# A change to a kernel

A Trainium2 kernel in raw Bass. Each change is traced through the code before it is run; then its result is given, and at the end why.

## The inputs

From the reference program:

~~~python
D_MODEL = 1024
BATCH = 1
SEQ = 256
DEPTH = 2
N_MIXERS = 4
N_MEM = 256
EPS = 1e-6
NEG = -1e30
D_FF = ((8 * D_MODEL // 3 + 255) // 256) * 256
POOL_WINDOWS = (2, 4, 8, 16)
POOL_GROUP = D_MODEL // len(POOL_WINDOWS)
NSA_HEADS = 16
NSA_KV_HEADS = 4
NSA_HEAD_DIM = D_MODEL // NSA_HEADS
NSA_CMP_BLOCK = 32
NSA_CMP_STRIDE = 16
NSA_SEL_BLOCK = 64
NSA_N_SELECT = 16
NSA_WINDOW = 512
NSA_CMP_HIDDEN = 4 * NSA_HEAD_DIM
NSA_Q_BLOCK = 64
NSA_KV_WIDTH = NSA_KV_HEADS * NSA_HEAD_DIM
NSA_FORCE = 1e4
NSA_IN_WIDTH = D_MODEL + 6 * NSA_KV_WIDTH + 3 * NSA_HEADS
GLA_HEADS = 4
GLA_DK = D_MODEL // 2 // GLA_HEADS
GLA_DV = D_MODEL // GLA_HEADS
GLA_GATE_RANK = 16
GLA_TAU = 16.0
GLA_CHUNK = 64
GLA_IN_WIDTH = 2 * GLA_HEADS * GLA_DK + 2 * GLA_HEADS * GLA_DV + GLA_GATE_RANK
CONV_WIDTH = 31
XATTN_HEADS = 4
XATTN_HEAD_DIM = D_MODEL // XATTN_HEADS
F32 = jnp.float32
DEPTH_2 = 1
HEAD_DIM = 64
DIFF_HEADS = 4
DIFF_V_DIM = 2 * HEAD_DIM
DSA_HEADS = 4
DSA_LATENT = 128
def setup_inputs(seed=0):
    out = dict(first_inputs(seed))
    for name, value in second_inputs(seed + 1).items():
        if name != "x":
            out[name + "_2"] = value
    return out
def setup_inputs(seed=0):
    import zlib
    import numpy as np
    out = dict(_drawn_inputs(seed))
    spreads = {}
    factors = {'ffn1_norm': 3.989,
     'mix_norm': 3.039,
     'xattn_norm': 8.0,
     'mem_norm': 8.0,
     'ffn2_norm': 5.268,
     'pool_b': 2.711,
     'norm_mix_2': 4.531,
     'gate_b_2': 8.0,
     'diff_lambda_2': 6.101,
     'diff_subln_2': 8.0,
     'dsa_kv_norm_2': 8.0,
     'norm_mlp_2': 3.582}
    for name, (base, spread) in spreads.items():
        noise = np.random.default_rng([zlib.crc32(name.encode()), seed]).standard_normal(out[name].shape)
        drawn = base * np.exp(spread * noise) if base else spread * noise
        out[name] = __import__('jax').numpy.asarray(drawn.astype(out[name].dtype))
    for name, factor in factors.items():
        out[name] = (out[name] * factor).astype(out[name].dtype)
    return out
~~~

## The kernel

This version passes the check below. Parts that the changes do not touch are left out, as marked.

~~~python
import math
from contextlib import ExitStack
import numpy as np
import concourse.bass as bass
from concourse import mybir
F32 = mybir.dt.float32
F32R = mybir.dt.float32r
ALU = mybir.AluOpType
ACT = mybir.ActivationFunctionType
AX = mybir.AxisListType.X
P = 128
D = 1024
S = 256
T = S // P
KD = D // P
# ... lines 16 to 19 left out
BIG = 3.0e38
SLOTS = 4
SLAB = 2048
NSA_H, NSA_G, NSA_R, NSA_DH = 16, 4, 4, 64
N_CMP, CMP_BLOCK, CMP_STRIDE, CMP_HID = 15, 32, 16, 256
COLS = dict(aq=0, ak=512, av=1024, bq=1536, bkv=2048, biq=2176, bik=2432, biw=2464,
            cq=2472, ck=2728, cv=2984, g=3240)
N_BUCKETS, MAX_DISTANCE = 32, 128
# ... lines 28 to 30 left out
C_IDENT, C_FLIP, C_CAUSAL, C_CMP, C_VIS = 0, 128, 256, 512, 544
C_HOT, C_BAND, C_END = 546, 930, 930 + 4 * 384
def constant_table():
# ... lines 34 to 45 left out
    half = N_BUCKETS // 2
# ... lines 47 to 52 left out
    for w, win in enumerate(POOL_WINDOWS):
        for tile, to in ((0, np.arange(S)), (1, np.arange(P, S))):
# ... lines 55 to 58 left out
            at = C_BAND + 384 * w + 256 * tile
# ... lines 60 to 73 left out
def build(nc, A, out, upto=None):
    ds = bass.ds
    with ExitStack() as ctx:
        def sb(name, shape, dt=F32):
            return ctx.enter_context(nc.sbuf_tensor(name, shape, dt))
        def sem(name):
            return ctx.enter_context(nc.semaphore(name))
# ... lines 81 to 85 left out
        aT_hi = sb("aT_hi", [P, KD, S], F32R)
        aT_lo = sb("aT_lo", [P, KD, S], F32R)
# ... lines 88 to 91 left out
        cst = sb("cst", [P, C_HOT])
        area = sb("area", [P, 14000])
        zero = sb("zero", [P, 512], F32R)
        small = sb("small", [P, 64])
        ps = ctx.enter_context(nc.psum_tensor("ps", [P, 8, 512], F32))
        ident = cst[:, C_IDENT:C_IDENT + 128]
        ssq, var, rstd = small[:, 0:2], small[:, 2:4], small[:, 4:6]
        minus_half = small[:, 6:8]
        nmx, den, rec = small[:, 8:14], small[:, 14:20], small[:, 20:26]
        landed = [sem(f"landed{s}") for s in range(SLOTS)]
        hi_ready = [sem(f"hi_ready{s}") for s in range(SLOTS)]
        lo_ready = [sem(f"lo_ready{s}") for s in range(SLOTS)]
        consumed = [sem(f"consumed{s}") for s in range(SLOTS)]
        stage_act, stage_dve = sem("stage_act"), sem("stage_dve")
        x_in, mem_in, const_in, gain_in = sem("x_in"), sem("mem_in"), sem("const_in"), [sem(f"gain_in{b}") for b in range(2)]
        zero_made, mix_in = sem("zero_made"), sem("mix_in")
        squared, rstd_made, rows_normed = sem("squared"), sem("rstd_made"), sem("rows_normed")
        rows_turned, aT_hi_made, aT_made = sem("rows_turned"), sem("aT_hi_made"), sem("aT_made")
        pool_step, act_step, dve_step = sem("pool_step"), sem("act_step"), sem("dve_step")
        act_evac, dve_evac = sem("act_evac"), sem("dve_evac")
        gate_half, silu_made, hid_made = sem("gate_half"), sem("silu_made"), sem("hid_made")
        hid_turned, hT_hi_made, hT_made = sem("hid_turned"), sem("hT_hi_made"), sem("hT_made")
# ... lines 114 to 119 stand in the diff
        ada_in, ada_summed, ones_made = sem("ada_in"), sem("ada_summed"), sem("ones_made")
        hot_in, dist_made, dist_out, skew_in = (sem(n) for n in ("hot_in", "dist_made", "dist_out", "skew_in"))
        lam_summed, row_in, gate_b_in, bias_turned = (sem(n) for n in ("lam_summed", "row_in", "gate_b_in", "bias_turned"))
        summed, powered, index_scored, lat_kept = (sem(n) for n in ("summed", "powered", "index_scored", "lat_kept"))
        branch_done, branch_kept, mask_row = sem("branch_done"), sem("branch_kept"), sem("mask_row")
        stored = sem("stored")
        kT = area[:, 0:2048].rearrange("p (k s) -> p k s", k=KD)
        vm = area[:, 2048:4096].rearrange("p (t d) -> p t d", t=T)
        qT = area[:, 4096:6144].rearrange("p (k s) -> p k s", k=KD)
        PT = area[:, 6144:8192]
        pool_b = area[:, 6144:7168]
        pool_s = area[:, 7168:8192]
# ... lines 132 to 138 stand in the diff
        vw = area[:, 8704:9216].rearrange("p (t n) -> p t n", t=T)
# ... lines 140 to 146 stand in the diff
        w2v = hsf[:, 656:784].rearrange("p (h n) -> p h n", h=2)
        kcT = xnf[:, 1568:1628]
        vcmp = xnf[0:15, 1628:1884]
        aTf_hi = aT_hi[:, :, :].rearrange("p k s -> p (k s)")
        aTf_lo = aT_lo[:, :, :].rearrange("p k s -> p (k s)")
# ... lines 152 to 167 left out
        bias = area[:, 12816:13840].rearrange("p (h k) -> p h k", h=4)
# ... lines 169 to 561 left out
        def _(act):
            stages, steps, uses, done = Count(), Count(), Uses(), Uses()
            c_sq, c_norm, c_turned, c_ffn, c_turn = Count(), Count(), Count(), Count(), Count()
            units, groups = Count(), Count()
# ... lines 566 to 573 left out
            def split(slot, n=None, doubled=False, transfers=2):
# ... lines 575 to 584 left out
                act.activation(to, of, ACT.Copy).then_inc(hi_ready[slot], 1)
# ... lines 586 to 600 left out
            def turned(banks):
                for b in range(banks):
                    act.wait_ge(rows_turned, c_turned.next())
                    t, k = b // 2, 4 * (b % 2)
                    act.activation(aT_hi[:, k:k + 4, t * P:(t + 1) * P],
                                   ps[:, b, :].rearrange("p (k n) -> p k n", k=4), ACT.Copy).then_inc(aT_hi_made, 1)
            class Act:
                def norm(self, m, mem=False, turn=True, keep=False, modulate=False):
# ... lines 609 to 611 left out
                    src = xn if mem else x
# ... lines 613 to 631 left out
                def ffn(self, w_in, w_out):
# ... lines 633 to 640 left out
                    def second_half(i):
                        act.wait_ge(hid_turned, fb + i + 1)
                        act.activation(hT_hi[:, 0:2, :], ps[:, 6, :], ACT.Copy).then_inc(hT_hi_made, 1)
# ... lines 644 to 655 left out
                def pool(self):
# ... lines 657 to 660 left out
                    for b in range(4):
                        act.wait_ge(rows_turned, c_turned.next())
                        act.activation(aT_hi[:, 2 * b:2 * b + 2, :], ps[:, b, :], ACT.Copy).then_inc(aT_hi_made, 1)
                    done.next(2)
                    leave()
                def query(self, l):
                    enter()
                    chunks(2, lambda c, b: act.activation(qT[:, 4 * c:4 * c + 2, :], ps[:, b, :], ACT.Copy,
                                                          scale=1.0 / 16))
                    leave()
                    next_slabs()
                def cross(self):
                    enter()
# ... lines 674 to 698 stand in the diff
                    out_hi(3)
                    units.next(8)
                    groups.next(4)
                    leave()
# ... lines 703 to 726 left out
                def nsa_compress(self):
                    enter()
                    act.activation(aTf_hi[:, 0:1920], area[:, 9344:11264], ACT.Copy).then_inc(aT_hi_made, 1)
# ... lines 730 to 737 left out
                    act.activation(kcT, ps[:, 2, 0:60], ACT.Copy)
                    act.wait_ge(cmp_made, 2)
                    act.activation(vcmp, ps[0:15, 3, 0:256], ACT.Copy)
                    leave()
                    next_slabs()
# ... lines 743 to 753 stand in the diff
                        gi, t, r = u // 4, u // 4 % 2, u % 4
# ... lines 755 to 773 stand in the diff
                    units.next(32)
                    groups.next(8)
                    leave()
                def ada(self, part):
                    enter()
                    if part == 0:
                        act.wait_ge(dist_made, 1)
                        act.activation(dist_rows, ps[0:12, 6, 0:384], ACT.Copy).then_inc(dist_made, 1)
                        act.wait_ge(lam_summed, 2)
                        act.activation(lam2, lam2, ACT.Exp).then_inc(dist_made, 1)
# ... lines 784 to 795 left out
                def diff_inputs(self):
                    enter()
                    def evac(c, b):
                        if c < 2:
                            return act.activation((aqT, akT)[c][:, 0:2, :], ps[:, b, :], ACT.Copy, scale=(0.125, 1.0)[c])
                        return act.activation(av[:, 0, :], ps[:, b, :], ACT.Copy)
                    chunks(3, evac)
                    leave()
                    next_slabs()
                    enter()
# ... lines 806 to 812 stand in the diff
                                              bias=nmx[:, b + j:b + j + 1], accum_out=den[:, b + j:b + j + 1])
                    last.then_inc(exped, 1)
                def diff(self):
                    enter()
                    def exps(u):
                        w = P * (u % 2 + 1)
                        self.exps(u, ((0, w), (w, w)), units.n + u)
                    def keep(u):
                        w = P * (u % 2 + 1)
                        act.wait_ge(probs_turned, units.n + u + 1)
                        if u >= 2:
                            act.wait_ge(pv_done, groups.n + u - 1)
                        act.activation(PTu[u % 2][:, 0:w], ps[:, 4 + u % 2, 0:w], ACT.Copy).then_inc(probs_kept, 1)
                    def out(u):
                        act.wait_ge(pv_done, groups.n + u + 1)
                        act.activation(oA[:, u % 2, u // 2, :], ps[:, 6 + u % 2, 0:P], ACT.Copy).then_inc(o_hi, 1)
# ... lines 829 to 861 left out
                def latent(self):
                    enter()
                    for t in range(T):
                        act.activation(score_part[:, P * t:P * t + P], kvn[:, t, :], ACT.Square, accum_out=ss8[:, t:t + 1]).then_inc(summed, 1)
# ... lines 866 to 869 left out
                def dsa(self, t):
                    enter()
                    w = P * (t + 1)
                    def keep(u):
                        act.wait_ge(probs_turned, units.n + u + 1)
                        act.activation(PTd[:, u, 0:t + 1, :], ps[:, 2 + u % 2, 0:w].rearrange("p (m q) -> p m q", q=P), ACT.Copy)\
                           .then_inc(probs_kept, 1)
# ... lines 877 to 881 left out
                    act.wait_ge(pv_done, groups.n + 1)
                    act.activation(o_lat, ps[:, 4, :], ACT.Copy).then_inc(lat_kept, 1)
# ... lines 884 to 888 left out
                def moba(self):
# ... lines 890 to 893 left out
                    def exps(u):
                        self.exps(u, ((0, P * (u % 2 + 1)),), units.n + u)
                    def keep(u):
                        w = P * (u % 2 + 1)
                        act.wait_ge(probs_turned, units.n + u + 1)
                        if u >= 2:
                            act.wait_ge(pv_done, groups.n + u - 1)
                        act.activation(PTu[u % 2][:, 0:w], ps[:, 2 + u % 2, 0:w], ACT.Copy).then_inc(probs_kept, 1)
# ... lines 902 to 908 left out
                    act.wait_ge(pv_done, groups.n)
# ... lines 910 to 957 left out
        def _(dve):
            stages, steps, uses, done = Count(), Count(), Uses(), Uses()
            c_norm, c_turned, c_ffn, c_turn = Count(), Count(), Count(), Count()
            units, groups, chunk_no = Count(), Count(), Count()
# ... lines 962 to 968 left out
            def step(ins):
                ins.then_inc(dve_step, 1)
                dve.wait_ge(dve_step, steps.next())
            def split(slot, n=None, doubled=False):
# ... lines 973 to 980 left out
                dve.tensor_tensor(lo, of, hi, ALU.subtract).then_inc(lo_ready[slot], 1)
# ... lines 982 to 994 left out
            def lower(b, dst_hi, dst_lo, src):
                dve.wait_ge(aT_hi_made, c_turned.next())
                dve.tensor_tensor(dst_lo, src, dst_hi, ALU.subtract).then_inc(aT_made, 1)
            class Dve:
                def norm(self, m, mem=False, turn=True, keep=False, modulate=False):
# ... lines 1000 to 1002 left out
                    src = xn if mem else x
# ... lines 1004 to 1013 left out
                    if turn:
                        for b in range(4):
                            t, k = b // 2, 4 * (b % 2)
                            at = (slice(None), slice(k, k + 4), slice(t * P, (t + 1) * P))
# ... lines 1018 to 1028 left out
                def ffn(self, w_in, w_out):
# ... lines 1030 to 1037 left out
                    def second_half(i):
                        dve.wait_ge(hT_hi_made, fb + i + 1)
                        dve.tensor_tensor(hT_lo[:, 0:2, :], ps[:, 6, :].rearrange("p (k n) -> p k n", k=2),
                                          hT_hi[:, 0:2, :], ALU.subtract).then_inc(hT_made, 1)
# ... lines 1042 to 1052 left out
                    for b in range(4):
                        t, c = b // 2, b % 2
                        at = x[:, t, 512 * c:512 * c + 512]
# ... lines 1056 to 1058 left out
                def pool(self):
                    enter()
                    split(2)
                    for b in range(4):
                        at = (slice(None), slice(2 * b, 2 * b + 2), slice(None))
# ... lines 1064 to 1072 left out
                def query(self, l):
                    enter()
                    chunks(2, lambda c, b: dve.tensor_scalar(qT[:, 4 * c + 2:4 * c + 4, :],
                                                             ps[:, b + 1, :].rearrange("p (k n) -> p k n", k=2), 1.0 / 16, None, ALU.mult))
                    leave()
                    next_slabs()
                def cross(self):
                    enter()
# ... lines 1081 to 1104 stand in the diff
                    out_lo(3)
                    units.next(8)
                    groups.next(4)
                    leave()
                def project(self, w, gated=False, behind=False):
                    enter()
                    if gated:
                        for b in range(4):
                            t, k = b // 2, 4 * (b % 2)
                            at = (slice(None), slice(k, k + 4), slice(t * P, (t + 1) * P))
                            lower(b, aT_hi[at], aT_lo[at], ps[:, b, :].rearrange("p (k n) -> p k n", k=4))
                    def evac(c, b):
                        for t in range(T):
                            at = x[:, t, 512 * c:512 * c + 512]
# ... lines 1119 to 1130 left out
                def nsa_inputs(self):
                    enter()
                    def evac(c, b):
# ... lines 1134 to 1136 left out
                        if c in (2, 3):
# ... lines 1138 to 1140 left out
                            for g in range(4):
                                for a in range(2):
                                    half = slice(64 * a, 64 * a + 64)
                                    src = ps[half, b + g // 2, 256 * (g % 2) + a:256 * (g % 2) + a + 255]
# ... lines 1145 to 1167 left out
                        done.next(2 * v)
                        done.next(2 * v + 1)
                    leave()
                    next_slabs()
# ... lines 1172 to 1204 stand in the diff
                            dve.wait_ge(ada_out[c % 2], 16 * (c // 2))
                        dve.wait_ge(ada_landed[s], 32 * (c + 1))
                        acc = ada_acc[c % 2]
                        for r in range(4):
                            w, k = raw[:, 2 + s, 512 * r:512 * r + 512], 4 * s + r
                            if k == 0:
                                last = dve.tensor_scalar(acc, w, condT[:, 0:1], None, ALU.mult)
                            else:
                                last = dve.scalar_tensor_tensor(out=acc, in0=w, scalar=condT[:, k:k + 1], in1=acc,
                                                                op0=ALU.mult, op1=ALU.add)
                            if r < 3:
                                step(last)
# ... lines 1217 to 1226 stand in the diff
                        if u % 4 == 0 and u:
                            out_lo(u // 4 - 1)
                    out_lo(7)
                    units.next(32)
                    groups.next(8)
# ... lines 1232 to 1247 left out
                def gate_inputs(self):
                    enter()
                    dve.wait_ge(gate_b_in, 32)
                    def evac(c, b):
                        at = bgate[:, :, 512 * c:512 * c + 512]
# ... lines 1253 to 1259 left out
                def diff_inputs(self):
# ... lines 1261 to 1271 left out
                    self.keep_bias(0)
                    dve.wait_ge(row_in, 16)
                    dve.tensor_scalar(subln, subln, 1.0 - LAM_INIT, None, ALU.mult)
                    leave()
# ... lines 1276 to 1282 stand in the diff
                            dve.wait_ge(probs_turned, U - 1)
                        for j in range(2):
                            last = dve.tensor_tensor_reduce(Pb[u % 2][:, w * j:w * j + w], ps[:, 2 * (u % 2) + j, 0:w],
                                                            bias[:, h, S - w:S], -1.0, BIG, ALU.add, ALU.min,
# ... lines 1287 to 1293 stand in the diff
                        step(dve.tensor_tensor(rec[:, b + 1:b + 2], rec[:, b + 1:b + 2], neg_lam, ALU.mult))
                        step(dve.tensor_scalar(p1, p1, rec[:, b + 1:b + 2], None, ALU.mult))
                        dve.scalar_tensor_tensor(out=p0, in0=p0, scalar=rec[:, b:b + 1], in1=p1, op0=ALU.mult, op1=ALU.add)\
                           .then_inc(weighed, 1)
                    top(0)
# ... lines 1299 to 1305 left out
                def diff_norm(self):
# ... lines 1307 to 1309 left out
                    dve.tensor_reduce(ss8, sq.rearrange("p (u e) -> p u e", u=8), AX.X, ALU.add).then_inc(summed, 1)
# ... lines 1311 to 1313 left out
                    dve.tensor_tensor(o8, o8, subln.unsqueeze(1).to_broadcast([P, 8, P]), ALU.mult).then_inc(branch_kept, 1)
# ... lines 1315 to 1345 left out
                def select(self, t):
# ... lines 1347 to 1350 left out
                    for h in range(8):
                        src = ps[:, h % 4, w * (h // 4):w * (h // 4) + w]
# ... lines 1353 to 1356 left out
                    for _ in range(TOPK // 8):
                        step(dve.max(top8, wk))
                        step(dve.match_replace(wk, top8, wk, -BIG))
                    dve.tensor_scalar(sel[:, 0:w], wk, -2.0e38, NEG, ALU.is_gt, ALU.mult)
                    leave()
                def dsa(self, t):
# ... lines 1363 to 1369 stand in the diff
                        step(dve.tensor_tensor(pb, bias[:, u, S - w:S], sel[:, 0:w], ALU.add))
                        dve.wait_ge(scored, U + 1)
                        dve.tensor_tensor_reduce(pb, ps[:, u % 2, 0:w], pb, -1.0, BIG, ALU.add, ALU.min,
                                                 nmx[:, b:b + 1]).then_inc(maxed, 1)
                    top(0)
                    for u in range(4):
                        if u + 1 < 4:
                            top(u + 1)
                        self.weigh_one(u, w)
                    units.next(4)
# ... lines 1380 to 1386 stand in the diff
                       .then_inc(weighed, 1)
                def moba(self):
                    enter()
                    self.keep_bias(2)
# ... lines 1391 to 1397 stand in the diff
                        dve.tensor_tensor_reduce(Pb[u % 2][:, 0:w], ps[:, u % 2, 0:w], bias[:, h, S - w:S], -1.0, BIG,
                                                 ALU.add, ALU.min, nmx[:, b:b + 1]).then_inc(maxed, 1)
                    top(0)
                    for u in range(8):
                        if u + 1 < 8:
                            top(u + 1)
# ... lines 1404 to 1407 left out
                def merge(self):
                    enter()
                    dve.wait_ge(aT_hi_made, c_turned.next())
                    dve.tensor_tensor(aTf_lo, yTf, aTf_hi, ALU.subtract).then_inc(aT_made, 1)
# ... lines 1412 to 1461 left out
                def mlp_round(self, i, fb):
                    for t in range(T):
                        dve.wait_ge(silu_made, 2 * (fb + i) + t + 1)
                        dve.tensor_tensor(hs[:, t, :], hs[:, t, :], ps[:, 4 + t, :], ALU.mult).then_inc(hid_made, 1)
                def mlp_turned(self, i, fb):
                    dve.wait_ge(hT_hi_made, fb + i + 1)
                    dve.tensor_tensor(hT_lo[:, :, :], ps[:, 6:8, :].rearrange("p b (k n) -> p (b k) n", k=2), hT_hi[:, :, :],
                                      ALU.subtract).then_inc(hT_made, 1)
# ... lines 1470 to 1476 left out
        def _(pe):
            stages, uses = Count(), Uses()
            c_norm, c_turned, c_ffn = Count(), Count(), Count()
            units, groups, chunk_no = Count(), Count(), Count()
# ... lines 1481 to 1525 left out
            class Pe:
# ... lines 1527 to 1606 left out
                    enter()
                    for c in range(2):
                        chunk(2 * c, 512, turned(bank()))
                def cross(self):
# ... lines 1611 to 1620 stand in the diff
                        U = units.n + u
                        pe.wait_ge(weighed, U + 1)
# ... lines 1623 to 1629 stand in the diff
                        if h >= 2:
# ... lines 1631 to 1644 stand in the diff
                    values(3)
                    units.next(8)
                    groups.next(4)
                def project(self, w, gated=False, behind=False):
# ... lines 1649 to 1666 left out
                def nsa_compress(self):
# ... lines 1668 to 1687 left out
                    for g in range(4):
                        for h in range(2):
                            last = pe.matmul(ps[0:N_CMP, 3, 64 * g:64 * g + 64], hidT[:, 1, h, N_CMP * g:N_CMP * g + N_CMP],
                                             w2v[:, h, :], start=h == 0, stop=h == 1)
                    last.then_inc(cmp_made, 1)
                def nsa_attend(self):
                    enter()
# ... lines 1695 to 1724 stand in the diff
                                    c = P * (j * (t + 1) + m)
# ... lines 1726 to 1736 stand in the diff
                    units.next(32)
                    groups.next(8)
                def ada(self, part):
                    enter()
# ... lines 1741 to 1764 left out
                def turn_probs(self, u, t, b, src=None):
                    U = units.n + u
                    pe.wait_ge(weighed, U + 1)
                    if u >= 2:
                        pe.wait_ge(probs_kept, U - 1)
                    for m in range(t + 1):
                        last = pe.transpose(ps[:, b, P * m:P * m + P], Pb[u % 2][:, P * m:P * m + P], ident)
                    last.then_inc(probs_turned, 1)
                def diff(self):
                    enter()
                    def score(u):
                        h, t = u // 2, u % 2
                        if u >= 2:
                            pe.wait_ge(maxed, units.n + u - 1)
                        for j in range(2):
                            half = slice(64 * j, 64 * j + 64)
                            last = pe.matmul(ps[:, 2 * (u % 2) + j, 0:P * (t + 1)], aqT[half, h, t * P:(t + 1) * P],
                                             akT[half, h, 0:P * (t + 1)], start=True, stop=True)
                        last.then_inc(scored, 1)
                    def values(u):
                        h, t = u // 2, u % 2
                        pe.wait_ge(probs_kept, units.n + u + 1)
                        if u >= 2:
                            pe.wait_ge(o_hi, 16 + u - 1)
# ... lines 1789 to 1791 left out
                        last.then_inc(pv_done, 1)
# ... lines 1793 to 1835 left out
                def dsa(self, t):
                    enter()
                    w = P * (t + 1)
                    def score(u):
                        if u >= 2:
                            pe.wait_ge(maxed, units.n + u - 1)
                        pe.matmul(ps[:, u % 2, 0:w], bqT[:, u, t * P:(t + 1) * P], kvT[:, 0:w], start=True, stop=True)\
                          .then_inc(scored, 1)
# ... lines 1844 to 1859 left out
                def moba(self):
                    self.turn_bias(2)
                    enter()
                    def score(u):
                        h, t = u // 2, u % 2
                        r, w = slice(64 * (h % 2), 64 * (h % 2) + 64), P * (t + 1)
                        if u >= 2:
                            pe.wait_ge(maxed, units.n + u - 1)
                        pe.matmul(ps[:, u % 2, 0:w], cqT[r, h // 2, t * P:(t + 1) * P], ckT[r, h // 2, 0:w],
                                  start=True, stop=True).then_inc(scored, 1)
# ... lines 1870 to 1887 left out
                def merge(self):
                    enter()
                    pe.wait_ge(aT_made, c_turned.next())
                    for br in range(3):
# ... lines 1892 to 1895 left out
                        for c in range(2):
                            for t in range(T):
                                o, tok = ps[:, 4 * (br % 2) + 2 * t + c, :], slice(t * P, (t + 1) * P)
                                n = (4, 2, 2)[br]
                                for k in range(n):
                                    kk = (0, 4, 6)[br] + k
                                    s, at = (c, 512 * k) if br == 0 else (br + 1, 1024 * k + 512 * c)
# ... lines 1903 to 1979 left out
~~~

## The check

Each version is built for the chip and then run in the instruction-level simulator with its race detector on. The run must end, and the outputs must be finite and agree with the reference within bounds. A version can fail by a data race, a semaphore race, a deadlock, NaN or inf, wrong values, a read of memory that it has not written, or a refusal by the build. The simulator fills memory that was never written with NaN and refuses most reads of bytes that still belong to an earlier tile. The race detector takes semaphore waits and drains, with what follows from them, as order. Queue order serves between TensorE's matmuls and transposes, except in the row-tile case below; on another engine it does not order a compute instruction's write after an earlier compute instruction's read, whatever the distance. It also counts as data races, when nothing orders them, two engines on one PSUM bank and 32-partition quadrant, reads included; two matmuls from different row tiles of one tiling mode into one bank and quadrant; and two Pool instructions in which different Q7 cores both read or both write the same 16 partitions, the cores being counted from each operand's start partition. A wait on an engine's compute instruction covers its earlier compute instructions. Most reads of SBUF or PSUM bytes last written under another tensor's name are refused, padding included.

## Change 1, to the kernel above

~~~diff
--- before.py
+++ after.py
@@ -114,6 +114,8 @@
         scored, maxed, exped, weighed = sem("scored"), sem("maxed"), sem("exped"), sem("weighed")
         probs_turned, probs_kept, pv_done = sem("probs_turned"), sem("probs_kept"), sem("pv_done")
         o_hi, o_kept = sem("o_hi"), sem("o_kept")
+        cmp_scored, cmp_centred, cmp_exped, cmp_weighed = (sem(f"cmp_{n}") for n in ("scored", "centred", "exped", "weighed"))
+        cmp_turned, cmp_kept = sem("cmp_turned"), sem("cmp_kept")
         pos_in, pos_made, w2_in, gelu_made, cmp_made = (sem(n) for n in ("pos_in", "pos_made", "w2_in", "gelu_made", "cmp_made"))
         cond_in, cond_made = sem("cond_in"), sem("cond_made")
         ada_landed, ada_used, ada_out = ([sem(f"{n}{b}") for b in range(2)] for n in ("ada_landed", "ada_used", "ada_out"))
@@ -132,7 +134,7 @@
         band = area[:, 8192:8192 + 4 * 384].rearrange("p (w c) -> p w c", w=4)
         xnf = xn[:, :, :].rearrange("p t n -> p (t n)")
         hsf = hs[:, :, :].rearrange("p t n -> p (t n)")
-        Pb = [xnf[:, 528 * b:528 * b + 528] for b in range(2)]
+        Pb = [xnf[:, 512 * b:512 * b + 512] for b in range(3)]
         ksT = area[:, 6144:7168].rearrange("p (g s) -> p g s", g=4)
         kwT = area[:, 7168:8192].rearrange("p (g s) -> p g s", g=4)
         vs = area[:, 8192:8704].rearrange("p (t n) -> p t n", t=T)
@@ -140,7 +142,9 @@
         gates = area[:, 9216:9312].rearrange("p (t n) -> p t n", t=T)
         blk = area[:, 9344:11264].rearrange("p (v j g n) -> p v j g n", v=2, j=16, g=4)
         nsaP = [area[:, 9344 + 2048 * b:11392 + 2048 * b].rearrange("p (r n) -> p r n", r=4) for b in range(2)]
-        nsaPc = [a.rearrange("p (r n) -> p r n", r=4) for a in (area[:, 13440:13952], xnf[:, 1056:1568])]
+        nsaPc = [a.rearrange("p (r n) -> p r n", r=4) for a in (area[:, 13440:13952], hsf[:, 512:1024])]
+        cmpP = hsf[:, 0:512].rearrange("p (t h n) -> p t h n", t=T, h=NSA_H)[:, :, :, 0:N_CMP]
+        cmp_max, cmp_rec = (xnf[:, c:c + 32].rearrange("p (t h) -> p t h", t=T) for c in (1888, 1920))
         pos_rows, posT = hsf[0:32, 0:128], hsf[:, 128:160]
         hidT = hsf[:, 160:400].rearrange("p (v h n) -> p v h n", v=2, h=2)
         w2k = hsf[:, 400:656].rearrange("p (h n) -> p h n", h=2)
@@ -674,25 +678,26 @@
                     def exps(u):
                         U = units.n + u
                         act.wait_ge(maxed, U + 1)
-                        if u >= 2:
-                            act.wait_ge(probs_turned, U - 1)
-                        act.activation(Pb[u % 2][:, 0:S], ps[:, u % 2, 0:S], ACT.Exp, bias=nmx[:, 3 * (u % 2):3 * (u % 2) + 1],
-                                       accum_out=den[:, 3 * (u % 2):3 * (u % 2) + 1]).then_inc(exped, 1)
+                        if u >= 3:
+                            act.wait_ge(probs_turned, U - 2)
+                        act.activation(Pb[u % 3][:, 0:S], ps[:, u % 3, 0:S], ACT.Exp, bias=nmx[:, 2 * (u % 3):2 * (u % 3) + 1],
+                                       accum_out=den[:, 2 * (u % 3):2 * (u % 3) + 1]).then_inc(exped, 1)
                     def keep(u):
                         h, t = u // 2, u % 2
                         act.wait_ge(probs_turned, units.n + u + 1)
                         if h >= 2:
                             act.wait_ge(pv_done, groups.n + h - 1)
                         act.activation(PTc(h)[:, :, t * P:(t + 1) * P],
-                                       ps[:, 2 + u % 2, 0:S].rearrange("p (m q) -> p m q", m=2),
+                                       ps[:, 3 + u % 2, 0:S].rearrange("p (m q) -> p m q", m=2),
                                        ACT.Copy).then_inc(probs_kept, 1)
                     def out_hi(h):
                         act.wait_ge(pv_done, groups.n + h + 1)
-                        act.activation(aT_hi[:, 2 * h:2 * h + 2, :], ps[:, 4 + h % 2, :], ACT.Copy).then_inc(o_hi, 1)
+                        act.activation(aT_hi[:, 2 * h:2 * h + 2, :], ps[:, 6 + h % 2, :], ACT.Copy).then_inc(o_hi, 1)
                     exps(0)
+                    exps(1)
                     for u in range(8):
-                        if u + 1 < 8:
-                            exps(u + 1)
+                        if u + 2 < 8:
+                            exps(u + 2)
                         keep(u)
                         if u % 2 == 0 and u:
                             out_hi(u // 2 - 1)
@@ -743,11 +748,11 @@
                 def nsa_attend(self):
                     enter()
                     def exps(u):
-                        U, t, b = units.n + u, u // 4 % 2, 3 * (u % 2)
+                        U, t, b = units.n + u, u // 4 % 2, 2 * (u % 3)
                         w = P * (t + 1)
                         act.wait_ge(maxed, U + 1)
-                        for j, (c, n) in enumerate(((512, N_CMP), (0, w), (w, w))):
-                            last = act.activation(Pb[u % 2][:, c:c + n], Pb[u % 2][:, c:c + n], ACT.Exp, scale=-1.0,
+                        for j, (c, n) in enumerate(((0, w), (w, w))):
+                            last = act.activation(Pb[u % 3][:, c:c + n], Pb[u % 3][:, c:c + n], ACT.Exp, scale=-1.0,
                                                   bias=nmx[:, b + j:b + j + 1], accum_out=den[:, b + j:b + j + 1])
                         last.then_inc(exped, 1)
                     def keep(u):
@@ -755,19 +760,29 @@
                         act.wait_ge(probs_turned, units.n + u + 1)
                         if gi >= 2:
                             act.wait_ge(pv_done, groups.n + gi - 1)
-                        act.activation(nsaPc[gi % 2][0:N_CMP, r, :], ps[0:N_CMP, 6 + u % 2, P:2 * P], ACT.Copy)
-                        act.activation(nsaP[gi % 2][:, r, 0:2 * P * (t + 1)], ps[:, 2 + u % 2, 0:2 * P * (t + 1)], ACT.Copy)\
+                        act.activation(nsaP[gi % 2][:, r, 0:2 * P * (t + 1)], ps[:, 3 + u % 2, 0:2 * P * (t + 1)], ACT.Copy)\
                            .then_inc(probs_kept, 1)
                     def out_hi(gi):
                         g, t = gi // 2, gi % 2
                         act.wait_ge(pv_done, groups.n + gi + 1)
                         act.activation(aT_hi[:, 2 * g:2 * g + 2, t * P:(t + 1) * P],
-                                       ps[:, 4 + gi % 2, 0:256].rearrange("p (j q) -> p j q", j=2), ACT.Copy).then_inc(o_hi, 1)
+                                       ps[:, 6 + gi % 2, 0:256].rearrange("p (j q) -> p j q", j=2), ACT.Copy).then_inc(o_hi, 1)
+                    def keep_cmp(gi):
+                        act.wait_ge(cmp_turned, gi + 1)
+                        if gi >= 2:
+                            act.wait_ge(pv_done, groups.n + gi - 1)
+                        act.activation(nsaPc[gi % 2][0:N_CMP], ps[0:N_CMP, 5, :].rearrange("p (r q) -> p r q", r=4), ACT.Copy)\
+                           .then_inc(cmp_kept, 1)
+                    act.wait_ge(cmp_centred, 1)
+                    act.activation(cmpP, cmpP, ACT.Exp).then_inc(cmp_exped, 1)
                     exps(0)
+                    exps(1)
                     for u in range(32):
-                        if u + 1 < 32:
-                            exps(u + 1)
+                        if u + 2 < 32:
+                            exps(u + 2)
                         keep(u)
+                        if u % 4 == 1:
+                            keep_cmp(u // 4)
                         if u % 4 == 0 and u:
                             out_hi(u // 4 - 1)
                     out_hi(7)
@@ -806,7 +821,7 @@
                     self.keep_bias(0)
                     leave()
                 def exps(self, u, segs, U):
-                    b = 3 * (u % 2)
+                    b = 2 * (u % 2)
                     act.wait_ge(maxed, U + 1)
                     for j, (c, n) in enumerate(segs):
                         last = act.activation(Pb[u % 2][:, c:c + n], Pb[u % 2][:, c:c + n], ACT.Exp, scale=-1.0,
@@ -1081,24 +1096,25 @@
                     def top(u):
                         U = units.n + u
                         dve.wait_ge(scored, U + 1)
-                        if u >= 2:
-                            dve.wait_ge(exped, U - 1)
-                        dve.tensor_reduce(nmx[:, 3 * (u % 2):3 * (u % 2) + 1], ps[:, u % 2, 0:S], AX.X, ALU.max, negate=True)\
+                        if u >= 3:
+                            dve.wait_ge(exped, U - 2)
+                        dve.tensor_reduce(nmx[:, 2 * (u % 3):2 * (u % 3) + 1], ps[:, u % 3, 0:S], AX.X, ALU.max, negate=True)\
                            .then_inc(maxed, 1)
                     def weigh(u):
-                        b = 3 * (u % 2)
+                        b = 2 * (u % 3)
                         dve.wait_ge(exped, units.n + u + 1)
                         step(dve.reciprocal(rec[:, b:b + 1], den[:, b:b + 1]))
-                        dve.tensor_scalar(Pb[u % 2][:, 0:S], Pb[u % 2][:, 0:S], rec[:, b:b + 1], None, ALU.mult)\
+                        dve.tensor_scalar(Pb[u % 3][:, 0:S], Pb[u % 3][:, 0:S], rec[:, b:b + 1], None, ALU.mult)\
                            .then_inc(weighed, 1)
                     def out_lo(h):
                         dve.wait_ge(o_hi, groups.n + h + 1)
-                        dve.tensor_tensor(aT_lo[:, 2 * h:2 * h + 2, :], ps[:, 4 + h % 2, :].rearrange("p (k n) -> p k n", k=2),
+                        dve.tensor_tensor(aT_lo[:, 2 * h:2 * h + 2, :], ps[:, 6 + h % 2, :].rearrange("p (k n) -> p k n", k=2),
                                           aT_hi[:, 2 * h:2 * h + 2, :], ALU.subtract).then_inc(o_kept, 1)
                     top(0)
+                    top(1)
                     for u in range(8):
-                        if u + 1 < 8:
-                            top(u + 1)
+                        if u + 2 < 8:
+                            top(u + 2)
                         weigh(u)
                         if u % 2 == 0 and u:
                             out_lo(u // 2 - 1)
@@ -1172,33 +1188,31 @@
                 def nsa_attend(self):
                     enter()
                     def top(u):
-                        U, t, b = units.n + u, u // 4 % 2, 3 * (u % 2)
+                        U, t, b = units.n + u, u // 4 % 2, 2 * (u % 3)
                         w = P * (t + 1)
                         dve.wait_ge(scored, U + 1)
-                        if u >= 2:
-                            dve.wait_ge(probs_turned, U - 1)
-                        causal = cst[:, C_CAUSAL + S - w:C_CAUSAL + S]
-                        for j, (c, n, src, mask) in enumerate((
-                                (512, N_CMP, ps[:, 6 + u % 2, 0:N_CMP], cst[:, C_CMP + 16 * t:C_CMP + 16 * t + N_CMP]),
-                                (0, w, ps[:, u % 2, 0:w], causal), (w, w, ps[:, u % 2, w:2 * w], causal))):
-                            last = dve.tensor_tensor_reduce(Pb[u % 2][:, c:c + n], src, mask, -1.0, BIG, ALU.add, ALU.min,
+                        if u >= 3:
+                            dve.wait_ge(probs_turned, U - 2)
+                        for j in range(2):
+                            last = dve.tensor_tensor_reduce(Pb[u % 3][:, w * j:w * j + w], ps[:, u % 3, w * j:w * j + w],
+                                                            cst[:, C_CAUSAL + S - w:C_CAUSAL + S], -1.0, BIG, ALU.add, ALU.min,
                                                             nmx[:, b + j:b + j + 1])
                         last.then_inc(maxed, 1)
                     def weigh(u):
-                        t, b = u // 4 % 2, 3 * (u % 2)
+                        t, b = u // 4 % 2, 2 * (u % 3)
                         w, h = P * (t + 1), 4 * (u // 8) + u % 4
                         dve.wait_ge(exped, units.n + u + 1)
-                        step(dve.reciprocal(rec[:, b:b + 3], den[:, b:b + 3]))
-                        step(dve.tensor_tensor(rec[:, b:b + 3], rec[:, b:b + 3], gates[:, t, 3 * h:3 * h + 3], ALU.mult))
-                        for j, (c, n) in enumerate(((512, N_CMP), (0, w), (w, w))):
-                            last = dve.tensor_scalar(Pb[u % 2][:, c:c + n], Pb[u % 2][:, c:c + n], rec[:, b + j:b + j + 1],
-                                                     None, ALU.mult)
+                        step(dve.reciprocal(rec[:, b:b + 2], den[:, b:b + 2]))
+                        for j in range(2):
+                            p = Pb[u % 3][:, w * j:w * j + w]
+                            last = dve.tensor_scalar(p, p, rec[:, b + j:b + j + 1], gates[:, t, 3 * h + 1 + j:3 * h + 2 + j],
+                                                     ALU.mult, ALU.mult)
                         last.then_inc(weighed, 1)
                     def out_lo(gi):
                         g, t = gi // 2, gi % 2
                         dve.wait_ge(o_hi, groups.n + gi + 1)
                         at = (slice(None), slice(2 * g, 2 * g + 2), slice(t * P, (t + 1) * P))
-                        dve.tensor_tensor(aT_lo[at], ps[:, 4 + gi % 2, 0:256].rearrange("p (j q) -> p j q", j=2),
+                        dve.tensor_tensor(aT_lo[at], ps[:, 6 + gi % 2, 0:256].rearrange("p (j q) -> p j q", j=2),
                                           aT_hi[at], ALU.subtract).then_inc(o_kept, 1)
                     def ada_slab(c, s):
                         if s == 0 and c >= 2:
@@ -1217,10 +1231,23 @@
                         last.then_inc(ada_used[s], 1)
                         dve.wait_ge(ada_used[s], c + 1)
                     dve.wait_ge(cond_made, 1)
+                    scores = ps[:, 7, :].rearrange("p (t h n) -> p t h n", t=T, h=NSA_H)[:, :, :, 0:N_CMP]
+                    mask = cst[:, C_CMP:C_CMP + 32].rearrange("p (t n) -> p t n", t=T)[:, :, 0:N_CMP]
+                    every = [P, T, NSA_H, N_CMP]
+                    dve.wait_ge(cmp_scored, 1)
+                    step(dve.tensor_tensor(cmpP, scores, mask.unsqueeze(2).to_broadcast(every), ALU.add))
+                    step(dve.tensor_reduce(cmp_max, cmpP, AX.X, ALU.max))
+                    dve.tensor_tensor(cmpP, cmpP, cmp_max.unsqueeze(3).to_broadcast(every), ALU.subtract).then_inc(cmp_centred, 1)
                     top(0)
+                    top(1)
+                    dve.wait_ge(cmp_exped, 1)
+                    step(dve.tensor_reduce(cmp_rec, cmpP, AX.X, ALU.add))
+                    step(dve.reciprocal(cmp_rec, cmp_rec))
+                    step(dve.tensor_tensor(cmp_rec, cmp_rec, gates[:, :, 0::3], ALU.mult))
+                    dve.tensor_tensor(cmpP, cmpP, cmp_rec.unsqueeze(3).to_broadcast(every), ALU.mult).then_inc(cmp_weighed, 1)
                     for u in range(32):
-                        if u + 1 < 32:
-                            top(u + 1)
+                        if u + 2 < 32:
+                            top(u + 2)
                         weigh(u)
                         if u < 24:
                             ada_slab(u // 2, u % 2)
@@ -1276,7 +1303,7 @@
                 def diff(self):
                     enter()
                     def top(u):
-                        U, h, t, b = units.n + u, u // 2, u % 2, 3 * (u % 2)
+                        U, h, t, b = units.n + u, u // 2, u % 2, 2 * (u % 2)
                         w = P * (t + 1)
                         dve.wait_ge(scored, U + 1)
                         if u >= 2:
@@ -1287,7 +1314,7 @@
                                                             nmx[:, b + j:b + j + 1])
                         last.then_inc(maxed, 1)
                     def weigh(u):
-                        b, w = 3 * (u % 2), P * (u % 2 + 1)
+                        b, w = 2 * (u % 2), P * (u % 2 + 1)
                         p0, p1 = Pb[u % 2][:, 0:w], Pb[u % 2][:, w:2 * w]
                         dve.wait_ge(exped, units.n + u + 1)
                         step(dve.reciprocal(rec[:, b:b + 2], den[:, b:b + 2]))
@@ -1363,7 +1390,7 @@
                     enter()
                     w = P * (t + 1)
                     def top(u):
-                        U, b = units.n + u, 3 * (u % 2)
+                        U, b = units.n + u, 2 * (u % 2)
                         pb = Pb[u % 2][:, 0:w]
                         if u >= 2:
                             dve.wait_ge(probs_turned, U - 1)
@@ -1380,7 +1407,7 @@
                     groups.next(1)
                     leave()
                 def weigh_one(self, u, w):
-                    b = 3 * (u % 2)
+                    b = 2 * (u % 2)
                     dve.wait_ge(exped, units.n + u + 1)
                     step(dve.reciprocal(rec[:, b:b + 1], den[:, b:b + 1]))
                     dve.tensor_scalar(Pb[u % 2][:, 0:w], Pb[u % 2][:, 0:w], rec[:, b:b + 1], None, ALU.mult)\
@@ -1391,7 +1418,7 @@
                     leave()
                     enter()
                     def top(u):
-                        U, h, b, w = units.n + u, u // 2, 3 * (u % 2), P * (u % 2 + 1)
+                        U, h, b, w = units.n + u, u // 2, 2 * (u % 2), P * (u % 2 + 1)
                         dve.wait_ge(scored, U + 1)
                         if u >= 2:
                             dve.wait_ge(probs_turned, U - 1)
@@ -1611,10 +1638,10 @@
                     enter()
                     def score(u):
                         h, t = u // 2, u % 2
-                        if u >= 2:
-                            pe.wait_ge(exped, units.n + u - 1)
+                        if u >= 3:
+                            pe.wait_ge(exped, units.n + u - 2)
                         for j in range(2):
-                            last = pe.matmul(ps[:, u % 2, 0:S], qT[:, 2 * h + j, t * P:(t + 1) * P], kT[:, 2 * h + j, :],
+                            last = pe.matmul(ps[:, u % 3, 0:S], qT[:, 2 * h + j, t * P:(t + 1) * P], kT[:, 2 * h + j, :],
                                              start=j == 0, stop=j == 1)
                         last.then_inc(scored, 1)
                     def turn(u):
@@ -1623,7 +1650,7 @@
                         if u >= 2:
                             pe.wait_ge(probs_kept, U - 1)
                         for m in range(2):
-                            last = pe.transpose(ps[:, 2 + u % 2, P * m:P * m + P], Pb[u % 2][:, P * m:P * m + P], ident)
+                            last = pe.transpose(ps[:, 3 + u % 2, P * m:P * m + P], Pb[u % 3][:, P * m:P * m + P], ident)
                         last.then_inc(probs_turned, 1)
                     def values(h):
                         pe.wait_ge(probs_kept, units.n + 2 * h + 2)
@@ -1631,14 +1658,15 @@
                             pe.wait_ge(o_kept, groups.n + h - 1)
                         for j in range(2):
                             for m in range(2):
-                                last = pe.matmul(ps[:, 4 + h % 2, S * j:S * j + S],
+                                last = pe.matmul(ps[:, 6 + h % 2, S * j:S * j + S],
                                                  vm[:, m, 256 * h + P * j:256 * h + P * j + P], PTc(h)[:, m, :],
                                                  start=m == 0, stop=m == 1)
                         last.then_inc(pv_done, 1)
                     score(0)
+                    score(1)
                     for u in range(8):
-                        if u + 1 < 8:
-                            score(u + 1)
+                        if u + 2 < 8:
+                            score(u + 2)
                         turn(u)
                         if u % 2 == 0 and u:
                             values(u // 2 - 1)
@@ -1695,30 +1723,27 @@
                     def score(u):
                         g, t, r = u // 8, u // 4 % 2, u % 4
                         half, w = slice(64 * (r % 2), 64 * (r % 2) + 64), P * (t + 1)
-                        if u >= 2:
-                            pe.wait_ge(maxed, units.n + u - 1)
-                            pe.wait_ge(probs_kept, units.n + u - 1)
+                        if u >= 3:
+                            pe.wait_ge(maxed, units.n + u - 2)
                         q = qT[half, 2 * g + r // 2, t * P:(t + 1) * P]
-                        pe.matmul(ps[:, 6 + u % 2, 0:N_CMP], q, kcT[half, N_CMP * g:N_CMP * g + N_CMP],
-                                  start=True, stop=True)
-                        pe.matmul(ps[:, u % 2, 0:w], q, ksT[half, g, 0:w], start=True, stop=True)
-                        pe.matmul(ps[:, u % 2, w:2 * w], q, kwT[half, g, 0:w], start=True, stop=True).then_inc(scored, 1)
+                        pe.matmul(ps[:, u % 3, 0:w], q, ksT[half, g, 0:w], start=True, stop=True)
+                        pe.matmul(ps[:, u % 3, w:2 * w], q, kwT[half, g, 0:w], start=True, stop=True).then_inc(scored, 1)
                     def turn(u):
                         U, t = units.n + u, u // 4 % 2
                         pe.wait_ge(weighed, U + 1)
                         if u >= 2:
                             pe.wait_ge(probs_kept, U - 1)
-                        pe.transpose(ps[0:N_CMP, 6 + u % 2, P:2 * P], Pb[u % 2][:, 512:512 + N_CMP], ident)
                         for m in range(2 * (t + 1)):
-                            last = pe.transpose(ps[:, 2 + u % 2, P * m:P * m + P], Pb[u % 2][:, P * m:P * m + P], ident)
+                            last = pe.transpose(ps[:, 3 + u % 2, P * m:P * m + P], Pb[u % 3][:, P * m:P * m + P], ident)
                         last.then_inc(probs_turned, 1)
                     def values(gi):
                         g, t = gi // 2, gi % 2
                         pe.wait_ge(probs_kept, units.n + 4 * gi + 4)
+                        pe.wait_ge(cmp_kept, gi + 1)
                         if gi >= 2:
                             pe.wait_ge(o_kept, groups.n + gi - 1)
                         for par in range(2):
-                            o = ps[64 * par:64 * par + 64, 4 + gi % 2, 0:256]
+                            o = ps[64 * par:64 * par + 64, 6 + gi % 2, 0:256]
                             pe.matmul(o, vcmp[:, 64 * g:64 * g + 64], nsaPc[gi % 2][0:N_CMP, par::2, :], start=True, stop=False)
                             for j, v in enumerate((vs, vw)):
                                 for m in range(t + 1):
@@ -1726,11 +1751,28 @@
                                     last = pe.matmul(o, v[:, m, 64 * g:64 * g + 64], nsaP[gi % 2][:, par::2, c:c + P],
                                                      start=False, stop=j == 1 and m == t)
                         last.then_inc(pv_done, 1)
+                    def turn_cmp(gi):
+                        g, t = gi // 2, gi % 2
+                        pe.wait_ge(cmp_weighed, 1)
+                        if gi:
+                            pe.wait_ge(cmp_kept, gi)
+                        for r in range(4):
+                            last = pe.transpose(ps[0:N_CMP, 5, P * r:P * r + P], cmpP[:, t, 4 * g + r, :], ident)
+                        last.then_inc(cmp_turned, 1)
+                    for t in range(T):
+                        for h in range(NSA_H):
+                            half, c = slice(64 * (h % 2), 64 * (h % 2) + 64), 16 * (NSA_H * t + h)
+                            last = pe.matmul(ps[:, 7, c:c + N_CMP], qT[half, h // 2, t * P:(t + 1) * P],
+                                             kcT[half, N_CMP * (h // 4):N_CMP * (h // 4) + N_CMP], start=True, stop=True)
+                    last.then_inc(cmp_scored, 1)
                     score(0)
+                    score(1)
                     for u in range(32):
-                        if u + 1 < 32:
-                            score(u + 1)
+                        if u + 2 < 32:
+                            score(u + 2)
                         turn(u)
+                        if u % 4 == 0:
+                            turn_cmp(u // 4)
                         if u % 4 == 0 and u:
                             values(u // 4 - 1)
                     values(7)
~~~

### Trace

1. The hunks in order.
- Six new `cmp_*` semaphores.
- `Pb` becomes three buffers of 512 in `xnf[0:1536]`.
- `nsaPc[1]` moves to `hsf[512:1024]`. New names: `cmpP` in `hsf[0:512]`, `cmp_max` and `cmp_rec` at `xnf[1888:1952]`.
- Act `cross`: depth 3, scores in banks 0-2, transposes 3-4, outputs 6-7, statistics at `2*(u%3)`.
- Act `nsa_attend`: same depth, the compressed segment leaves `exps` and `keep`; new `keep_cmp` reads bank 5; one Exp over `cmpP`.
- Act shared `exps`: `b` becomes `2*(u%2)`.
- Dve `cross`: the same banks and depth.
- Dve `nsa_attend`: two segments, gate folded into `tensor_scalar`, compressed softmax read from bank 7.
- Dve `diff`, `dsa`, `weigh_one`, `moba`: `b` becomes `2*(u%2)`.
- Pe `cross`: the same banks and depth.
- Pe `nsa_attend`: the compressed matmul leaves `score` along with the `probs_kept` wait; new `turn_cmp` into bank 5; 32 compressed score matmuls into bank 7.

2. The new bank 7 loop on Pe. `half = slice(64*(h%2), 64*(h%2)+64)` and `c = 16*(16*t+h)`.
- t=0, h=0: operands `qT[0:64, 0, 0:128]` and `kcT[0:64, 0:15]`, output `ps[:, 7, 0:15]`.
- t=0, h=1: operands `qT[64:128, 0, 0:128]` and `kcT[64:128, 0:15]`, output `ps[:, 7, 16:31]`.
- t=1, h=0: c=256, rows 0-63. t=1, h=15: c=496, columns 496:511, rows 64-127. All columns lie inside 512.
The Trainium skill, "TensorE: Matmul & The Clock Gate", states that the tile's row position follows the operands' start partition. So h=0 is row tile 0 and h=1 is row tile 64. Both have K=64 and M=128, hence one tiling mode. Both write all four quadrants of bank 7.

3. Does anything order h=0 against h=1? The loop body holds only `pe.matmul`. The single `then_inc(cmp_scored, 1)` sits on `last`, after all 32, and there is no `wait_ge` or drain in the loop. The check grants queue order between TensorE instructions except in the row-tile case, and it counts two matmuls from different row tiles of one tiling mode into one bank and quadrant as a race when nothing orders them. The Trainium skill, "PSUM — Partial Sum Buffer", says that different row tiles cannot use one bank at once and that software must synchronise them; disjoint columns give no relief. Every adjacent pair of the 32 matmuls is such a conflict, whatever the schedule.

4. The removed matmul avoided this. It wrote `ps[:, 6 + u % 2, 0:N_CMP]` with `half` from `r % 2`, and `r = u % 4`, so `r % 2 == u % 2`: bank 6 always took rows 0-63 and bank 7 rows 64-127. The new loop drops that pairing.

5. New `score` in `nsa_attend` with `u % 3`. Bank 0 takes u=0 (rows 0-63) and u=3 (rows 64-127). Is that pair unordered as well? `score(3)` waits `maxed >= n+1`, which Dve raises on the last instruction of `top(0)`, which waited `scored >= n+1` on the last matmul of `score(0)`. The chain orders the pair and also frees the bank from Dve's read. At u=31, bank 1, the wait is `maxed >= n+29`, from `top(28)`, and 28 % 3 = 1.

6. `cross`, which runs through K=128 matmuls.
- `score(3)` into bank 0 waits `exped >= n+1`; `exps(0)` had waited `maxed`, so both readers of bank 0 are finished.
- `exps(3)` writes `Pb[0]` after `probs_turned >= n+1`, the transposes of unit 0. It writes `den[0]`, read by `weigh(0)`; `turn(0)` waited `weighed`, issued after the `step` on the reciprocal.
- `top(3)` writes `nmx[0]` after `exped >= n+1`.
- `weigh(3)` rewrites `rec[0]`; it waits `exped >= n+4`, which descends from `turn(0)` and so from `weighed` of unit 0.
- `turn(2)` into bank 3 waits `probs_kept >= n+1`. `values(2)` into bank 6 waits `o_kept`.
- Progress: Pe issues `score(u+2)` needing `exped` of u-1, and `exps(u+2)` needs `turn(u-1)`, issued one trip earlier. No cycle.

7. Statistics columns. `b` is 0, 2 or 4 with two entries each, so columns 0-5 of the six-wide `nmx`, `den`, `rec`. In `diff`, `dsa` and `moba` both engines now use 0 and 2. In `nsa_attend`, `top(3)` waits `probs_turned >= n+1`, which covers `exps(0)` and `weigh(0)` through `weighed`.

8. SBUF placement. `Pb` ends at 1536, below `kcT` at 1568. `vcmp` ends at 1884, below `cmp_max` at 1888; `cmp_rec` ends at 1952 of 2048. `cmpP` and `nsaPc[1]` overlay `pos_rows` of `nsa_inputs` and `hidT`, `w2k` and `w2v` of `nsa_compress`. The bodies of `enter` and `leave`, and the shape of `hs`, are left out, so that hand-over is not decided here. `cmpP` is written by Dve on 15 of each 16 columns, and every later reader uses the same view.

9. The compressed softmax chain. Dve waits `cmp_scored`, steps through the add and the max, and raises `cmp_centred`. Act waits for it and raises `cmp_exped`; Dve waits for that, steps three times and raises `cmp_weighed`. `turn_cmp` waits `cmp_weighed >= 1`. `gates[:, :, 0::3]` gives 16 entries at 3h, the first gate as before; `3*h+1+j` gives the other two. Each score matmul has `start=True`, which clears bits and not data, and none accumulates, so the values in bank 7 would stand.

10. Bank 5. `turn_cmp(gi)` at u=4gi waits `cmp_kept >= gi`, raised by `keep_cmp(gi-1)` at Act's u=4gi-3. `keep_cmp(gi)` waits `cmp_turned >= gi+1` and, from gi=2, `pv_done` of gi-2 before overwriting `nsaPc[gi%2]`. `values(gi)` waits `cmp_kept >= gi+1`. For gi=7: turned at u=28, kept at u=29, consumed after the loop.

11. Bank 7 reuse. `values(1)` writes bank 7 after Dve's read of `scores`; it follows `turn_cmp(0)`'s wait on `cmp_weighed`, a later Dve instruction. In `values`, `par` selects output partitions 0-63 or 64-127, different quadrants, with operands starting at partition 0.

12. The wait removed from `score` was `probs_kept >= n+u-1`. It guarded banks 6-7 against `keep`'s copy of the compressed transposes, which are gone from there; `turn` keeps its own `probs_kept` wait for banks 3-4.

13. Weighing. The deepened pipelines, the moved banks and the new semaphores close on printed waits, with no cycle found. One fault is certain on every schedule: the loop in steps 2-3 sends matmuls from row tiles 0 and 64 back to back into bank 7 on the same quadrants with no wait between them. It comes at the start of `nsa_attend`, ahead of the rest of the changed code there. The expected result is a data race report, a PSUM bank conflict between the h=0 and h=1 matmuls.

Verdict before the run: it fails with a data race (chance of passing: 4 in 100).

### Result

The version failed with a data race.

~~~text
PsumBankConflict: PSUM bank conflict (core 0): PE WRITE(ps) and the earlier PE WRITE(ps) both use PSUM bank 7, partitions 0-31, and nothing orders them: the earlier instruction is PE instruction #4484 and engine PE is only synchronized with PE instructions through #4483. PSUM collision: two Tensor Engine matmuls from different row tiles (stationary operands at SBUF partitions 0 and 64, tiling mode 64x128) write the same PSUM bank quadrant (partitions 0-127 and 0-127) without ordering. The PE array runs different row tiles of one tiling mode concurrently; on trn2 this is NRT error 1004 (PSUM_COLLISION) at 4 or more fp32 columns per matmul and silently wrong sums at 1-2 columns.
Prior Instruction I-6892 :  PE Matmult wait:S[stage_dve]>=19 out=[dt.float32@ps_set+3584:[[4096, 128], [1, 15]]] in=[dt.float32@xn_set+1568:[[2048, 64], [1, 15]], dt.float32@area_set+4096:[[14000, 64], [1, 128]]] start_tensor_calc=True stop_tensor_calc=True tile_size=(64, 128) tile_position=(0, 0) 
Current Instruction I-6893 :  PE Matmult out=[dt.float32@ps_set+3600:[[4096, 128], [1, 15]]] in=[dt.float32@xn_set+132640:[[2048, 64], [1, 15]], dt.float32@area_set+900096:[[14000, 64], [1, 128]]] start_tensor_calc=True stop_tensor_calc=True tile_size=(64, 128) tile_position=(64, 0) 
~~~

## Trying a fix

Steps 2-3 found it: PE #4484 (stationary row tile 64, `ps` column 16) follows #4483 (row tile 0) unordered into bank 7. A repair must order the two row tiles; grouping heads by parity needs one completion wait and no second bank.

~~~diff
--- before.py
+++ after.py
@@ -1235,5 +1235,5 @@
                     mask = cst[:, C_CMP:C_CMP + 32].rearrange("p (t n) -> p t n", t=T)[:, :, 0:N_CMP]
                     every = [P, T, NSA_H, N_CMP]
-                    dve.wait_ge(cmp_scored, 1)
+                    dve.wait_ge(cmp_scored, 2)
                     step(dve.tensor_tensor(cmpP, scores, mask.unsqueeze(2).to_broadcast(every), ALU.add))
                     step(dve.tensor_reduce(cmp_max, cmpP, AX.X, ALU.max))
@@ -1760,10 +1760,14 @@
                             last = pe.transpose(ps[0:N_CMP, 5, P * r:P * r + P], cmpP[:, t, 4 * g + r, :], ident)
                         last.then_inc(cmp_turned, 1)
-                    for t in range(T):
-                        for h in range(NSA_H):
-                            half, c = slice(64 * (h % 2), 64 * (h % 2) + 64), 16 * (NSA_H * t + h)
-                            last = pe.matmul(ps[:, 7, c:c + N_CMP], qT[half, h // 2, t * P:(t + 1) * P],
-                                             kcT[half, N_CMP * (h // 4):N_CMP * (h // 4) + N_CMP], start=True, stop=True)
-                    last.then_inc(cmp_scored, 1)
+                    for par in range(2):
+                        if par:
+                            pe.wait_ge(cmp_scored, 1)
+                        half = slice(64 * par, 64 * par + 64)
+                        for t in range(T):
+                            for h in range(par, NSA_H, 2):
+                                c = 16 * (NSA_H * t + h)
+                                last = pe.matmul(ps[:, 7, c:c + N_CMP], qT[half, h // 2, t * P:(t + 1) * P],
+                                                 kcT[half, N_CMP * (h // 4):N_CMP * (h // 4) + N_CMP], start=True, stop=True)
+                        last.then_inc(cmp_scored, 1)
                     score(0)
                     score(1)
~~~

The 16 even-head matmuls share row tile 0 and finish before `cmp_scored` reaches 1; only then do the 16 odd-head ones start from row tile 64. VectorE now waits for 2, so it reads a complete bank 7 and cannot collide with the second group. Columns stay unchanged. The added PE wait depends only on earlier PE work. The remaining risk is the overlay in `hs` and `xn`, whose other users and stage hand-over are partly left out. Chance of passing: 83 in 100.

The patched version passed the check.

The run confirms that one completion wait between the two parity groups clears the race; the patched version was not run on a chip. It cures the fault and keeps the whole change.

The first cause misnumbers: "the earlier instruction is PE instruction #4484" is the h=0 matmul, row tile 0, and #4483 is only how far PE is synchronized. Nor must a repair order the two row tiles: odd heads in bank 7 and even heads in bank 6, with the read of `scores` changed to match, would also avoid this conflict.

## Why change 1 failed

The rule comes from the message and agrees with the Trainium skill, "PSUM — Partial Sum Buffer": software must order different row tiles of one tiling mode that write one bank and quadrant. Each matmul writes 15 fp32 columns, at least the 4 at which both give error 1004, so a chip would likely be harmed too (not run). Before the change, `r % 2 == u % 2` in `ps[:, 6 + u % 2, 0:N_CMP]` kept one row tile per bank.

The trace in hindsight. Steps 2 and 3 decided it, and they hold. Step 8 left the overlay of `cmpP` and `nsaPc[1]` on the `nsa_compress` buffers open, because `enter`, `leave` and the shape of `hs` are left out. The patched version differs from the failing one only in the compressed-score loop and the wait on `cmp_scored`, so its pass settles that hand-over in the simulator, along with the depth-3 waits of steps 5 to 7 and the bank 5 waits of step 10. The trace named no second fault, and the run showed none.

To carry over. When matmuls of one tiling mode whose operands start in different row tiles, here at SBUF partitions 0 and 64, are batched into one loop, check that different row tiles write different PSUM banks or different 32-partition quadrants, or that a wait on completion or an explicit drain separates them; disjoint columns of one bank and quadrant do not protect them.
